# A change to a kernel

A Trainium2 kernel in raw Bass for eight cores. Each change is traced through the code before it is run; then its result is given, and at the end why.

## The inputs

From the reference program:

~~~python
D_MODEL = 1024
BATCH = 4
SEQ = 8192
DEPTH = 1
HEAD_DIM = 64
HEADS_PER_GROUP = 4
DILATED_PATTERNS = ((128, 1), (512, 4), (2048, 16))
N_GROUPS_A = 3
N_HEADS_A = N_GROUPS_A * HEADS_PER_GROUP
ATTN_WIDTH = N_HEADS_A * HEAD_DIM
ATTN_OUT_WIDTH = HEADS_PER_GROUP * HEAD_DIM
ALIBI_SPAN = 8.0
MASK_VALUE = -1e30
CONV_WIDTH = 768
CONV_K = 3
N_BRANCHES = 2
IN_COLS = 3 * ATTN_WIDTH + 3 * CONV_WIDTH + N_BRANCHES * D_MODEL
N_EXPERT_GROUPS = 4
EXPERTS_PER_GROUP = 8
N_EXPERTS = N_EXPERT_GROUPS * EXPERTS_PER_GROUP
TOP_K_WITHIN = 2
EXPERT_FF = 512
RMS_EPS = 1e-6
kernel_name = "hybrid_dilated_attn_shortconv_hmoe_encoder"
def setup_inputs(seed: int = 0) -> dict:
    key = jax.random.key(seed)
    ks = jax.random.split(key, 20)
    f32 = jnp.float32
    D = D_MODEL
    def nrm(k, shape, fan_in):
        return jax.random.normal(k, shape, f32) * (fan_in ** -0.5)
    return {
        "x": jax.random.normal(ks[0], (BATCH, SEQ, D), f32),
        "norm_mix_g": 1.0 + 0.02 * jax.random.normal(ks[1], (DEPTH, D), f32),
        "w_in": nrm(ks[2], (DEPTH, D, IN_COLS), D),
        "b_gate": 0.01 * jax.random.normal(ks[3], (DEPTH, N_BRANCHES * D), f32),
        "conv_w": nrm(ks[4], (DEPTH, CONV_K, CONV_WIDTH), CONV_K),
        "w_attn_out": nrm(ks[5], (DEPTH, ATTN_OUT_WIDTH, D), ATTN_OUT_WIDTH),
        "w_conv_out": nrm(ks[6], (DEPTH, CONV_WIDTH, D), CONV_WIDTH),
        "w_out": nrm(ks[7], (DEPTH, D, D), D),
        "norm_ffn_g": 1.0 + 0.02 * jax.random.normal(ks[8], (DEPTH, D), f32),
        "w_route_group": nrm(ks[9], (DEPTH, D, N_EXPERT_GROUPS), D),
        "b_route_group": 0.01 * jax.random.normal(ks[10], (DEPTH, N_EXPERT_GROUPS), f32),
        "w_route_expert": nrm(ks[11], (DEPTH, D, N_EXPERTS), D),
        "b_route_expert": 0.01 * jax.random.normal(ks[12], (DEPTH, N_EXPERTS), f32),
        "w1": nrm(ks[13], (DEPTH, N_EXPERTS, D, EXPERT_FF), D),
        "w3": nrm(ks[14], (DEPTH, N_EXPERTS, D, EXPERT_FF), D),
        "w2": nrm(ks[15], (DEPTH, N_EXPERTS, EXPERT_FF, D), EXPERT_FF),
        "norm_final_g": 1.0 + 0.02 * jax.random.normal(ks[16], (D,), f32),
    }
~~~

## The kernel

This version passes the check below. Parts that the changes do not touch are left out, as marked.

~~~python
import numpy as np
from contextlib import ExitStack
import concourse.bass as bass
import concourse.mybir as mybir
from concourse.bass_utils import run_bass_kernel_spmd
F32 = mybir.dt.float32
BF16 = mybir.dt.bfloat16
I32 = mybir.dt.int32
AF = mybir.ActivationFunctionType
ALU = mybir.AluOpType
AX = mybir.AxisListType
D = 1024
U = 2048
HALO = 1024
EXT = U + 2 * HALO
NT_EXT = EXT // 128
NT_OWN = U // 128
DIL = (1, 4, 16)
# ... lines 19 to 34 left out
def sl_(start, step, n=128):
    return slice(start, start + (n - 1) * step + 1, step)
# ... lines 37 to 39 left out
class Late:
    def __init__(self, fn):
        self.fn = fn
# ... lines 43 to 48 left out
class Buf:
    __slots__ = ("name", "w", "r", "sem", "cnt", "bar")
    def __init__(self, name, bar=True):
        self.name = name
        self.bar = bar
        self.w = None
        self.r = {}
        self.sem = None
        self.cnt = 0
class Sched:
    CE = ("pe", "act", "dve", "pool")
    ALL = ("pe", "act", "dve", "pool", "sp")
    def __init__(self, nc, es):
        self.nc = nc
        self.es = es
        self.prog = {e: [] for e in self.ALL}
        self.esem = {e: es.enter_context(nc.semaphore("es_" + e)) for e in self.CE}
        self.ecnt = {e: 0 for e in self.CE}
        self.waited = {e: {} for e in self.ALL}
        self.nsem = 0
        self.ninstr = 0
        self.dma_bufs = []
        self.semcache = {}
        self.regs = {}
    def _wait(self, eng, ev):
        if ev is None:
            return
        sem, val = ev
        if eng == "pe" and sem is self.esem["pe"]:
            return
        key = id(sem)
        if self.waited[eng].get(key, 0) >= val:
            return
        self.waited[eng][key] = val
        self.prog[eng].append(("w", None, sem, val))
    def _deps(self, eng, reads, writes):
        for b in reads:
            self._wait(eng, b.w)
        for b in writes:
            self._wait(eng, b.w)
            for ev in list(b.r.values()):
                self._wait(eng, ev)
    def _commit(self, ev, reads, writes):
        sem, val = ev
        for b in reads:
            b.r[id(sem)] = ev
# ... lines 95 to 97 left out
    def op(self, eng, fns, reads=(), writes=()):
        self._deps(eng, reads, writes)
        if not isinstance(fns, (list, tuple)):
            fns = [fns]
        calls = [f(REC) for f in fns]
        for c in calls[:-1]:
            self.prog[eng].append(("i", c, None, 0))
        self.ecnt[eng] += 1
        sem = self.esem[eng]
        self.prog[eng].append(("i", calls[-1], sem, 1))
        ev = (sem, self.ecnt[eng])
        self._commit(ev, reads, writes)
        self.ninstr += len(fns)
        return ev
    def dma(self, q, fn, reads=(), writes=(), sembuf=None):
        self._deps(q, reads, writes)
        b = sembuf
        if b.sem is None:
            if b.name in self.semcache:
                old = self.semcache[b.name]
                b.sem, b.cnt = old.sem, old.cnt
                self.dma_bufs.remove(old)
            else:
                b.sem = self.es.enter_context(self.nc.semaphore("ds%d" % self.nsem))
                self.nsem += 1
            self.semcache[b.name] = b
            self.dma_bufs.append(b)
        b.cnt += 16
        self.prog[q].append(("i", fn(REC), b.sem, 16))
        ev = (b.sem, b.cnt)
        self._commit(ev, reads, writes)
        return ev
    def replay(self, eng, e):
        for kind, c, sem, inc in self.prog[eng]:
            if kind == "w":
                e.wait_ge(sem, inc)
            elif kind == "f":
                c(e)
            else:
# ... lines 137 to 151 left out
                if sem is not None:
                    ins.then_inc(sem, inc)
    def reg(self, e, key, ap, hi, mod=1):
# ... lines 155 to 158 left out
    def run(self, eng, fn, reads=()):
        self._deps(eng, reads, ())
        self.prog[eng].append(("f", fn, None, 0))
    def barrier(self, engs=None, skip=()):
        engs = engs or self.ALL
        for e in engs:
            for x in self.CE:
                if self.ecnt[x] > 0:
                    self._wait(e, (self.esem[x], self.ecnt[x]))
        for b in self.dma_bufs:
            if b.bar and b not in skip:
                for e in engs:
                    self._wait(e, (b.sem, b.cnt))
def build_nc(NU):
    nc = bass.Bass("TRN2", target_bir_lowering=False)
    es_outer = ExitStack()
    with es_outer as es:
        S = Sched(nc, es)
        def din(name, shape):
            return nc.dram_tensor(name, list(shape), F32, kind="ExternalInput").ap()
        x_d = din("x", [NU, EXT, D])
# ... lines 180 to 197 left out
        abias_d = din("abias", [128, 3 * 2 * 4 * 128])
# ... lines 199 to 204 left out
        def sb(name, shape, dt):
            return es.enter_context(nc.sbuf_tensor(name, list(shape), dt))
        ident_bf = sb("ident_bf", [128, 128], BF16)
        ones_bf = sb("ones_bf", [128, 64], BF16)
        g1col = sb("g1col", [128, 8], F32)
        g2col = sb("g2col", [128, 8], F32)
# ... lines 211 to 226 left out
        def view(off, shape, dt):
            n = 1
            for s_ in shape[1:]:
                n *= s_
            esz = 2 if dt == BF16 else 4
            nb = n * esz
            assert off % 4 == 0 and nb % 4 == 0 and off + nb <= ARENA, (off, nb)
            ap = arena[:, off // 4:(off + nb) // 4]
            if dt != F32:
                ap = ap.bitcast(dt)
            if len(shape) == 3:
                ap = ap.rearrange("p (a b) -> p a b", a=shape[1])
            elif len(shape) == 4:
                ap = ap.rearrange("p (a b c) -> p a b c", a=shape[1], b=shape[2])
            return ap
        KB = 1024
        banks = [es.enter_context(nc.psum_tensor("bank%d" % i, [128, 512], F32)) for i in range(8)]
        pb = [Buf("bank%d" % i) for i in range(8)]
# ... lines 245 to 253 left out
        S.dma("pool", lambda e: e.dma_start(out=ident_bf[:, :], in_=ident_d[:, :]), writes=[b_ident], sembuf=b_ident)
        def load_consts():
            for q, b, dst, src in (
# ... lines 257 to 266 left out
                S.dma(q, lambda e, dst=dst, src=src: e.dma_start(out=dst, in_=src), sembuf=b)
            for b in (b_const, b_constp):
                b.w = (b.sem, b.cnt)
        S.op("dve", [lambda e: e.memset(ones_bf[:, :], 1.0), lambda e: e.memset(mhalf[:, :], -0.5)], writes=[b_ones])
        def norm_sq(src_ap, src_bufs, sq_ap, sq_buf, si):
            st = b_stat[si % 64]
            ca = stat_a[:, si % 64:si % 64 + 1]
            S.op("act", lambda e: e.activation(out=sq_ap, in_=src_ap, func=AF.Square, accum_out=ca),
                 reads=src_bufs, writes=[sq_buf, st])
        def norm_rstd(si):
            st = b_stat[si % 64]
            ca = stat_a[:, si % 64:si % 64 + 1]
            cb = stat_b[:, si % 64:si % 64 + 1]
            cc = stat_c[:, si % 64:si % 64 + 1]
            S.op("pool", lambda e: e.tensor_scalar(out=cb, in0=ca, scalar1=1.0 / D, scalar2=1e-6, op0=ALU.mult, op1=ALU.add),
                 reads=[], writes=[st])
            S.op("pool", lambda e: e.tensor_tensor(out=cc, in0=cb, in1=mhalf[:, 0:1], op=ALU.pow), reads=[b_ones], writes=[st])
            return cc, st
        def norm_fin(src_ap, src_bufs, gcol, dst_ap, dst_buf, xn_ap, xn_buf, si, pbank, on_dve=False):
            st = b_stat[si % 64]
            cc = stat_c[:, si % 64:si % 64 + 1]
            if on_dve:
                S.op("dve", lambda e: e.tensor_scalar(out=xn_ap, in0=src_ap, scalar1=cc, scalar2=None, op0=ALU.mult),
                     reads=src_bufs + [st], writes=[xn_buf])
            else:
                S.op("act", lambda e: e.activation(out=xn_ap, in_=src_ap, func=AF.Identity, scale=cc),
                     reads=src_bufs + [st], writes=[xn_buf])
            pt = bank_bf(pbank)
            S.op("pe", [lambda e, c=c: e.transpose(out=pt[:, c, :], in_=xn_ap[:, c * 128:(c + 1) * 128], identity=ident_bf[:, :])
                        for c in range(8)], reads=[xn_buf, b_ident], writes=[pb[pbank]])
            S.op("dve", lambda e: e.tensor_tensor(out=dst_ap, in0=pt[:, :, :], in1=gcol[:, :].unsqueeze(2).to_broadcast([128, 8, 128]), op=ALU.mult),
                 reads=[pb[pbank], b_const], writes=[dst_buf])
        b_wb = Buf("wb", bar=False)
        pc = [0]
        def precast(n):
            if pc[0] >= 3 * NE:
                return
            S._wait("pool", (S.esem["pe"], S.ecnt["pe"]))
            while n > 0 and pc[0] < 3 * NE:
# ... lines 306 to 308 left out
                js = slice(j * 4096, (j + 1) * 4096)
                S.dma("pool", lambda e, ex=ex, js=js: e.dma_start(out=wb_d[ex][:, js], in_=wexp_d[ex][:, js]), sembuf=b_wb)
# ... lines 311 to 340 stand in the diff
            def load_qkv(g):
# ... lines 342 to 372 stand in the diff
            pTs = [view(A3 + i * KB, [128, 512], BF16) for i in range(NSL)]
            Ssb = [view(A3 + 4 * KB + i * 2 * KB, [128, 512], F32) for i in range(NSL)]
            b_pT = [Buf("pT%d" % i) for i in range(NSL)]
# ... lines 376 to 381 stand in the diff
            pbi = 0
            evac_i = 0
            for g in range(3):
                dil = DIL[g]
# ... lines 386 to 392 stand in the diff
                    if evac_i % 2 == 0:
                        S.op("act", lambda e: e.copy(out=dst, in_=src), reads=reads, writes=writes)
                    else:
                        S.op("dve", lambda e: e.tensor_copy(out=dst, in_=src), reads=reads, writes=writes)
                for c in range(2):
# ... lines 398 to 420 stand in the diff
                for i0 in range(0, len(vlist), 2):
                    if i0 == 8:
                        precast(1)
                    bk = pbi % 4
                    pbi += 1
                    pair = vlist[i0:i0 + 2]
# ... lines 427 to 436 stand in the diff
                    evac(v_sb[:, vl0:vl0 + n, :], banks[bk][:, 0:256 * n].rearrange("p (a b) -> p a b", a=n), [pb[bk]], [b_v])
                if g + 1 < 3:
                    load_qkv(g + 1)
# ... lines 440 to 443 left out
                def emit_S(i):
                    r, j, kk = steps[i]
                    kt = j + kk
                    bk = 2 + (i % NSL)
                    ks = HALO + r + dil * (128 * kt - 64) - kbase
                    qs = r + dil * 128 * j
# ... lines 450 to 457 stand in the diff
                    kcol = kbias[:, u * NVT_ALL + vt:u * NVT_ALL + vt + 1]
                    S.op("dve", lambda e: e.tensor_tensor(out=Ssb[sl], in0=banks[bk][:, :], in1=ab_sb[:, g * 2 + kk, :], op=ALU.add),
                         reads=[pb[bk], b_ab], writes=[b_Ssb[sl]])
                    S.op("act", lambda e: e.activation(out=pTs[sl], in_=Ssb[sl], func=AF.Exp, bias=kcol, scale=0.125),
                         reads=[b_Ssb[sl], b_const], writes=[b_pT[sl]])
                def emit_rest(i):
                    r, j, kk = steps[i]
                    kt = j + kk
                    sl = i % NSL
                    vl = vt_local(g, r, kt)
                    nb = 6 + ((i // 2) % 2)
                    fns = []
                    for hp in range(2):
                        for h in (hp, 2 + hp):
                            fns.append(lambda e, h=h, hp=hp, nb=nb: e.matmul(
                                banks[nb][64 * hp:64 * hp + 64, (h // 2) * 128:(h // 2 + 1) * 128], lhsT=v_sb[:, vl, h * 64:(h + 1) * 64],
                                rhs=pTs[sl][:, h * 128:(h + 1) * 128], start=(kk == 0 and h == hp), stop=(kk == 1),
                                skip_group_check=True, tile_position=(0, 64 * hp)))
# ... lines 476 to 481 left out
                    if kk == 1:
                        qs = r + dil * 128 * j
# ... lines 484 to 491 left out
                emit_S(2)
                for i in range(len(steps)):
# ... lines 494 to 500 stand in the diff
            ybT = view(A1, [128, 6, U], BF16)
            b_attn, b_yb = Buf("attn_T"), Buf("ybT")
            def attn_norm(tb):
                blk = slice(tb * 512, (tb + 1) * 512)
# ... lines 505 to 509 left out
            UW = U + 2
            cg_sb = [view(o, [128, 512], F32) for o in (A1 + 44 * KB + 512, A3 + 22 * KB)]
            cge = view(A1 + 46 * KB + 512, [128, 4], F32)
            c1_sb = [view(A1 + 24 * KB + i * 2 * KB, [128, 512], F32) for i in range(2)]
            u_sb = [view(A1 + 28 * KB + i * 8256, [128, UW], F32) for i in range(2)]
            b_cg = [Buf("cg%d" % i) for i in range(2)]
# ... lines 516 to 530 stand in the diff
                      writes=[b_bun[sl][2]], sembuf=b_bun[sl][2])
                S.dma("pool", lambda e: e.dma_start(out=wg_b[sl].rearrange("p a c n -> p (a c n)"), in_=wgt_d[dcol]),
                      writes=[b_bun[sl][0]], sembuf=b_bun[sl][0])
            def conv_in(c, tb, it):
                wv_ = wcv[c % 2]
# ... lines 536 to 542 stand in the diff
                                                      start=(dc == 0), stop=(dc == 7)) for dc in range(8)]
# ... lines 544 to 553 stand in the diff
                S.op("pe", mm(bC, 0, own, 0, 512), reads=[bwv] + hb, writes=[pb[bC]])
                S.op("act", lambda e: e.copy(out=cg_sb[ss], in_=banks[bA][:, :]), reads=[pb[bA]], writes=[b_cg[ss]])
                S.op("dve", lambda e: e.tensor_tensor(out=uu[:, 1 + tb * 512:513 + tb * 512], in0=cg_sb[ss], in1=banks[bB][:, :], op=ALU.mult),
                     reads=[b_cg[ss], pb[bB]], writes=[b_u[c % 2]])
            def conv_out(c, tb, it):
                ss = it % 2
                c1 = c1_sb[ss]
                uu = u_sb[c % 2]
# ... lines 562 to 564 left out
                S.op("dve", lambda e: e.scalar_tensor_tensor(out=c1, in0=uu[:, o + 1:o + 513], scalar=cwcol[:, c, 1:2], in1=c1, op0=ALU.mult, op1=ALU.add),
                     reads=[b_u[c % 2]], writes=[b_c1[ss]])
                S.op("dve", lambda e: e.scalar_tensor_tensor(out=c1, in0=uu[:, o + 2:o + 514], scalar=cwcol[:, c, 2:3], in1=c1, op0=ALU.mult, op1=ALU.add),
# ... lines 568 to 576 stand in the diff
            load_wcv(1)
            S.dma("pool", lambda e: e.dma_start(out=wout_sb.rearrange("p c n -> p (c n)"), in_=wout_d), writes=[b_wout], sembuf=b_wout)
            its = [(c, tb) for c in range(6) for tb in range(4)]
            for it, (c, tb) in enumerate(its):
# ... lines 581 to 584 left out
                conv_in(c, tb, it)
                if it > 0:
# ... lines 587 to 620 stand in the diff
                    S.op("pe", [lambda e, c=c: e.matmul(banks[bYB][:, :], lhsT=wco_b[sl][:, c, :], rhs=ybT[:, c, blk],
                                                        start=(c == 0), stop=(c == 5)) for c in range(6)],
# ... lines 623 to 632 stand in the diff
                    S.op("act", lambda e: e.activation(out=g1s, in_=banks[bG1][:, :], func=AF.Sigmoid, bias=bgate[:, 8 + dcol:9 + dcol]),
                         reads=[pb[bG1], b_const], writes=[b_gt[gs + 1]])
                    S.op("dve", lambda e: e.tensor_tensor(out=g0s, in0=g0s, in1=banks[bYA][:, :], op=ALU.mult),
# ... lines 636 to 673 stand in the diff
                norm_sq(acc[ot], [b_xin[ot]], sq4, b_sq4, ot)
                norm_rstd(ot)
            for ot in range(NT_OWN):
# ... lines 677 to 681 left out
                p4_rest(ot)
                if ot >= 1:
# ... lines 684 to 693 stand in the diff
        w1v = view(KEEP, [128, T], F32)
        w2v = view(KEEP + 128, [128, T], F32)
# ... lines 696 to 699 left out
        off = [0, 0]
        def rv(shape, dt=F32):
# ... lines 702 to 705 left out
            if off[0] + nb > off[1]:
                off[0], off[1] = regions.pop(0)
            assert off[0] + nb <= off[1], (off, nb)
# ... lines 709 to 717 stand in the diff
        c4 = rc[:, 288:292]
        c8 = rc[:, 292:300]
# ... lines 720 to 762 left out
        ek = rv([128, 4])
        cmp6 = rv([128, 5])
# ... lines 765 to 774 stand in the diff
        ring8 = arena[:, :].bitcast(mybir.dt.uint8)
        ring_at = lambda r, o, n: ring8[:, bass.ds(r + 2 * o, 2 * n)].bitcast(BF16)
        regs = {}
        def ring_load(j):
# ... lines 779 to 782 left out
            S.dma("sp", lambda e: e.dma_start(out=Late(lambda: ring_at(regs["ld"][1], 0, WROW)),
                                              in_=Late(lambda: wb_d[bass.ds(regs["ld"][0], 1)].rearrange("a p n -> p (a n)")),
                                              cond=Late(lambda: regs["ld"][2])),
                  reads=[b_wb], writes=[b_ring[j % RING]], sembuf=b_ring[j % RING])
        def gather(j):
            S.dma("pool", lambda e: e.indirect_dma_start(out=xg[j % NXG], out_offset=None, in_=xn_d,
                                                         in_offset=bass.IndirectOffsetOnAxis(ap=tok_i[:, j:j + 1], axis=0),
                                                         bounds_check=Late(lambda: NTOK - 1), oob_is_err=False),
                  reads=[b_tok], writes=[b_xg[j % NXG]], sembuf=b_xg[j % NXG])
        S.op("pool", [lambda e, i=i: e.memset(xg[i], 0.0) for i in range(NXG)], writes=b_xg)
        coarse = logits[:, :, 0:4]
        fine = logits[:, :, 4:36].rearrange("p t (g e) -> p t g e", g=4)
        LG = [b_log]
        def bc(ap, n):
            return ap.unsqueeze(2).to_broadcast([128, T, n])
# ... lines 798 to 860 left out
        dv(lambda e: e.tensor_reduce(out=q6, in_=cmp6, axis=AX.X, op=ALU.add))
        dv(lambda e: e.scalar_tensor_tensor(out=ek[:, 2:3], in0=q6, scalar=-float(RING), in1=ek[:, 2:3], op0=ALU.mult, op1=ALU.add))
        dv(lambda e: e.tensor_scalar(out=ek[:, 2:3], in0=ek[:, 2:3], scalar1=float(2 * WROW), scalar2=None, op0=ALU.mult))
        S.op("dve", lambda e: e.tensor_copy(out=tab_i, in_=ek), reads=[b_r], writes=[b_tab])
        S.barrier(("sp", "dve", "pool"))
        NEARLY = 3
        for j in range(NEARLY):
            ring_load(j)
        for hf in range(2):
            dv(lambda e, hf=hf: e.tensor_tensor(out=Sv[:, hf * 16:(hf + 1) * 16, :], in0=banks[hf][:, :].rearrange("p (t e) -> p t e", e=NE),
# ... lines 871 to 910 left out
        dv(lambda e: e.tensor_tensor(out=w1v, in0=pg, in1=sg, op=ALU.mult), (), [b_gate])
# ... lines 912 to 918 stand in the diff
        hid = [view(o2 + 4 * KB + i * KB, [128, 512], BF16) for i in range(2)]
        b_hid = [Buf("hid%d" % i) for i in range(2)]
        hT2 = [view(o2 + 6 * KB + i * KB, [128, 4, 128], BF16) for i in range(2)]
        b_hT2 = [Buf("hT2%d" % i) for i in range(2)]
# ... lines 923 to 929 stand in the diff
            S.op("pe", [lambda e, c=c: e.transpose(out=pt[:, c, :], in_=xv[:, c * 128:(c + 1) * 128], identity=ident_bf[:, :]) for c in range(8)],
                 reads=[b_xg[j % NXG], b_ident], writes=[pb[0]])
# ... lines 932 to 952 left out
        def m_down(j):
            for hf in range(2):
                bk = 4 + 2 * (j % 2) + hf
# ... lines 956 to 964 left out
            S.dma("pool", lambda e: e.indirect_dma_start(out=z_d, out_offset=bass.IndirectOffsetOnAxis(ap=tok2_i[:, j:j + 1], axis=0),
                                                         in_=ys[j % NYS], in_offset=None, bounds_check=Late(lambda: 2 * NTOK - 1), oob_is_err=False),
                  reads=[b_ys[j % NYS], b_tok], sembuf=b_ys[j % NYS])
# ... lines 968 to 986 left out
        S.barrier()
        gF = view(0, [128, D], F32)
        b_gF = Buf("gF")
        S.dma("sp", lambda e: e.dma_start(out=gF, in_=gf_d.partition_broadcast(128)), writes=[b_gF], sembuf=b_gF)
# ... lines 991 to 999 left out
        def c_load(t):
            i = t % NC_
            S.dma("sp", lambda e: e.dma_start(out=xrs[i], in_=x1_d[t * 128:(t + 1) * 128, :]), writes=[b_xr[i]], sembuf=b_xr[i])
            S.dma("sp", lambda e: e.dma_start(out=yas[i].rearrange("p k d -> p (k d)"), in_=z_d[t * 256:(t + 1) * 256, :].rearrange("(p k) d -> p (k d)", k=2)),
                  writes=[b_ya[i]], sembuf=b_ya[i])
# ... lines 1005 to 1015 left out
        for t in range(T):
            if t + 1 < T:
                c_add(t + 1)
            sl = t % 4
# ... lines 1020 to 1022 left out
            S.dma("sp", lambda e, t=t, sl=sl: e.dma_start(out=out_d[t * 128:(t + 1) * 128, :], in_=ost[sl]),
                  reads=[b_ost[sl]], sembuf=b_ost[sl])
            if t + NC_ - 1 < T:
                c_load(t + NC_ - 1)
        for b in S.dma_bufs:
            S._wait("sp", (b.sem, b.cnt))
# ... lines 1029 to 1058 left out
def key_bias(unit_start, seq_len):
    kb = np.zeros((128, NVT_ALL), dtype=np.float32)
    p = np.arange(128)
    for g in range(3):
        dil = DIL[g]
# ... lines 1064 to 1114 left out
        for uu in range(NU):
# ... lines 1116 to 1126 left out
    if NU not in _NC_CACHE:
# ... lines 1128 to 1146 left out
~~~

## The check

Each version is built for the chip and then run in the instruction-level simulator with its race detector on. The run must end, and the outputs must be finite and agree with the reference within bounds. A version can fail by a data race, a semaphore race, a deadlock, NaN or inf, wrong values, a read of memory that it has not written, or a refusal by the build. The simulator fills memory that was never written with NaN and refuses most reads of bytes that still belong to an earlier tile.

## Change 1, to the kernel above

~~~diff
--- before.py
+++ after.py
@@ -311,30 +311,44 @@
             b_wb.w = (b_wb.sem, b_wb.cnt)
         logits = view(198 * KB, [128, NTT, 36], F32)
         b_log = Buf("logits")
+        A1 = 64 * KB
+        A3 = 160 * KB
         NXS = 8
-        xts = [view(64 * KB + i * 4 * KB, [128, D], F32) for i in range(NXS)]
+        hT = view(0, [128, 8, EXT], BF16)
+        b_hT = [Buf("hT%d" % t) for t in range(8)]
         b_xt = [Buf("xt%d" % i) for i in range(NXS)]
-        late_st = []
-        def p1_dma(u, t):
-            S.dma("sp", lambda e: e.dma_start(out=xts[t % NXS], in_=x_d[u, t * 128:(t + 1) * 128, :]),
-                  writes=[b_xt[t % NXS]], sembuf=b_xt[t % NXS])
+        b_xn = [Buf("xn%d" % i) for i in range(4)]
+        b_sq = Buf("sq")
+        b_xin = [Buf("xin%d" % i) for i in range(7)]
+        b_xn4 = [Buf("xn4_%d" % i) for i in range(5)]
+        def hcol(u, c):
+            return (c + 2048 * u) % EXT
+        def hbuf(u, c0, n):
+            c = hcol(u, c0)
+            return b_hT[c // 512:(c + n - 1) // 512 + 1]
+        class P1:
+            def __init__(self, u, t0, tiles, xts, bxt, xns, bxn, sq, banks_, si0, dve_odd):
+                self.u, self.t0, self.n = u, t0, tiles
+                self.xts, self.bxt, self.xns, self.bxn, self.sq = xts, bxt, xns, bxn, sq
+                self.banks, self.si0, self.dve_odd = banks_, si0, dve_odd
+            def dma(self, i):
+                if i < self.n:
+                    xt, b, t, u = self.xts[i % len(self.xts)], self.bxt[i % len(self.xts)], self.t0 + i, self.u
+                    S.dma("sp", lambda e: e.dma_start(out=xt, in_=x_d[u, t * 128:(t + 1) * 128, :]), writes=[b], sembuf=b)
+            def stat(self, i):
+                if i < self.n:
+                    k = i % len(self.xts)
+                    norm_sq(self.xts[k], [self.bxt[k]], self.sq, b_sq, self.si0 + i)
+                    norm_rstd(self.si0 + i)
+            def fin(self, i):
+                k, m = i % len(self.xts), i % len(self.xns)
+                c = hcol(self.u, (self.t0 + i) * 128)
+                norm_fin(self.xts[k], [self.bxt[k]], g1col, hT[:, :, c:c + 128], b_hT[c // 512], self.xns[m], self.bxn[m],
+                         self.si0 + i, self.banks[i % len(self.banks)], on_dve=self.dve_odd and i % 2 == 1)
         for u in range(NU):
-            if u > 0:
-                S.barrier(skip=late_st)
-            hT = view(0, [128, 8, EXT], BF16)
-            b_hT = [Buf("hT%d" % t) for t in range(8)]
-            xns = [view(108 * KB + i * 2 * KB, [128, D], BF16) for i in range(2)]
-            b_xn = [Buf("xn%d" % i) for i in range(2)]
-            sq = view(124 * KB, [128, D], BF16)
-            b_sq = Buf("sq")
-            if u == 0:
-                for t in range(NXS - 1):
-                    p1_dma(u, t)
-                    if t == 3:
-                        load_consts()
             A1 = 64 * KB
             A3 = 160 * KB
-            wqkv = view(A1 + 48 * KB, [128, 3, 8, 256], BF16)
+            wqkv = view(A1 + 16 * KB, [128, 3, 8, 256], BF16)
             b_wqkv = [Buf("wqkv_%d" % j) for j in range(3)]
             ab_sb = view(A3 + 12 * KB, [128, 6, 512], F32)
             b_ab = Buf("abias")
@@ -342,31 +356,34 @@
                 for j in range(3):
                     S.dma("pool", lambda e, j=j, g=g: e.dma_start(out=wqkv[:, j, :, :].rearrange("p c n -> p (c n)"), in_=wqkv_d[g][j]),
                           writes=[b_wqkv[j]], sembuf=b_wqkv[j])
-            load_qkv(0)
             if u == 0:
+                p1 = P1(0, 0, NT_EXT, [view(128 * KB + i * 4 * KB, [128, D], F32) for i in range(NXS)], b_xt,
+                        [view(96 * KB + i * 2 * KB, [128, D], BF16) for i in range(4)], b_xn, view(104 * KB, [128, D], BF16), (0, 1, 2, 3), 0, True)
+                for t in range(NXS - 1):
+                    p1.dma(t)
+                    if t == 3:
+                        load_consts()
                 S.op("dve", lambda e: e.memset(ones_sq[:, :], 1.0), writes=[b_rc2])
-            for t in range(2):
-                norm_sq(xts[t], [b_xt[t]], sq, b_sq, t)
-                norm_rstd(t)
-            for t in range(NT_EXT):
-                if t + NXS - 1 < NT_EXT:
-                    p1_dma(u, t + NXS - 1)
-                if t + 2 < NT_EXT:
-                    norm_sq(xts[(t + 2) % NXS], [b_xt[(t + 2) % NXS]], sq, b_sq, t + 2)
-                    norm_rstd(t + 2)
-                norm_fin(xts[t % NXS], [b_xt[t % NXS]], g1col, hT[:, :, t * 128:(t + 1) * 128], b_hT[t // 4],
-                         xns[t % 2], b_xn[t % 2], t, t % 2, on_dve=(t % 2 == 1))
-                if t == NT_EXT - NXS:
-                    S.dma("sp", lambda e: e.dma_start(out=ab_sb, in_=abias_d.rearrange("p (a b) -> p a b", a=6)), writes=[b_ab], sembuf=b_ab)
-            S.barrier()
-            if u == 0:
+                for t in range(2):
+                    p1.stat(t)
+                for t in range(NT_EXT):
+                    p1.dma(t + NXS - 1)
+                    p1.stat(t + 2)
+                    p1.fin(t)
+                    if t == 8:
+                        S._wait("pool", (S.esem["pe"], S.ecnt["pe"]))
+                        load_qkv(0)
+                S.barrier()
                 S.op("dve", [lambda e: e.tensor_copy(out=Lb[:, :], in_=rc[:, 0:128]), lambda e: e.tensor_copy(out=iob[:, :], in_=rc[:, 128:256])],
                      reads=[b_const], writes=[b_rc2])
-            q_sb = view(A1, [128, 2, 2, U], BF16)
-            k_sb = view(A1 + 16 * KB, [128, 2, EXT], BF16)
-            v_sb = view(A1 + 32 * KB, [128, 32, 256], BF16)
+            else:
+                b_wqkv = b_wqkv_next
+                S.barrier(skip=b_xin + b_xn4)
+            q_sb = view(A1, [128, 2, U], BF16)
+            k_sb = view(A1 + 28 * KB, [128, 2, EXT], BF16)
+            v_sb = view(A1 + 44 * KB, [128, 32, 256], BF16)
             b_q, b_k, b_v = Buf("q"), Buf("k"), Buf("v")
-            S.op("dve", [lambda e: e.memset(q_sb[64:128, :, 0, :], 0.0), lambda e: e.memset(q_sb[0:64, :, 1, :], 0.0)], writes=[b_q])
+            S.dma("sp", lambda e: e.dma_start(out=ab_sb, in_=abias_d.rearrange("p (a b) -> p a b", a=6)), writes=[b_ab], sembuf=b_ab)
             acc_od = view(128 * KB, [128, 4, U], F32)
             b_acc_od = Buf("acc_od")
             NSL = 4
@@ -376,6 +393,10 @@
             b_Ssb = [Buf("Ssb%d" % i) for i in range(NSL)]
             wcv = [view(A3 + 24 * KB + i * 6 * KB, [128, 3, 8, 128], BF16) for i in range(2)]
             b_wcv = [Buf("wcv%d" % i) for i in range(2)]
+            if u > 0:
+                for b in b_xin + b_xn4:
+                    for d in (b_q, b_k, b_wcv[0]):
+                        d.r[id(b.sem)] = (b.sem, b.cnt)
             def load_wcv(c):
                 S.dma("pool", lambda e: e.dma_start(out=wcv[c % 2].rearrange("p j c n -> p (j c n)"), in_=wcv_d[c]),
                       writes=[b_wcv[c % 2]], sembuf=b_wcv[c % 2])
@@ -386,7 +407,8 @@
                 bw = b_wqkv
                 kbase = HALO - 64 * dil
                 klen = U + 128 * dil
-                kblocks = [(kbase + o, min(512, klen - o)) for o in range(0, klen, 512)]
+                kcuts = [kbase, 2048, kbase + klen] if u > 0 else [kbase, kbase + klen]
+                kblocks = [(o, min(512, hi - o)) for lo, hi in zip(kcuts, kcuts[1:]) for o in range(lo, hi, 512)]
                 def evac(dst, src, reads, writes):
                     nonlocal evac_i
                     evac_i += 1
@@ -398,23 +420,23 @@
                     for tb in range(4):
                         bk = pbi % 4
                         pbi += 1
-                        t0 = HALO + tb * 512
+                        t0 = hcol(u, HALO + tb * 512)
                         S.op("pe", [lambda e, dc=dc, bk=bk, c=c, t0=t0: e.matmul(banks[bk][:, :], lhsT=wqkv[:, 0, dc, c * 128:(c + 1) * 128],
                                                                               rhs=hT[:, dc, t0:t0 + 512], start=(dc == 0), stop=(dc == 7))
                                     for dc in range(8)], reads=[bw[0], b_hT[t0 // 512]], writes=[pb[bk]])
-                        S.op("act", lambda e: e.copy(out=q_sb[0:64, c, 0, tb * 512:(tb + 1) * 512], in_=banks[bk][0:64, :]), reads=[pb[bk]], writes=[b_q])
-                        S.op("dve", lambda e: e.tensor_copy(out=q_sb[64:128, c, 1, tb * 512:(tb + 1) * 512], in_=banks[bk][64:128, :]), reads=[pb[bk]], writes=[b_q])
+                        evac(q_sb[:, c, tb * 512:(tb + 1) * 512], banks[bk][:, :], [pb[bk]], [b_q])
                 precast(1)
                 for c in range(2):
                     if c == 1:
                         precast(1)
-                    for t0, kn in kblocks:
+                    for e0, kn in kblocks:
                         bk = pbi % 4
                         pbi += 1
+                        t0 = hcol(u, e0)
                         S.op("pe", [lambda e, dc=dc, bk=bk, c=c, t0=t0, kn=kn: e.matmul(banks[bk][:, 0:kn], lhsT=wqkv[:, 1, dc, c * 128:(c + 1) * 128],
                                                                               rhs=hT[:, dc, t0:t0 + kn], start=(dc == 0), stop=(dc == 7))
                                     for dc in range(8)], reads=[bw[1]] + b_hT[t0 // 512:(t0 + kn - 1) // 512 + 1], writes=[pb[bk]])
-                        evac(k_sb[:, c, t0 - kbase:t0 - kbase + kn], banks[bk][:, 0:kn], [pb[bk]], [b_k])
+                        evac(k_sb[:, c, e0 - kbase:e0 - kbase + kn], banks[bk][:, 0:kn], [pb[bk]], [b_k])
                 nkt = NVT[g] // dil
                 vlist = [(r, kt) for r in range(dil) for kt in range(nkt)]
                 precast(1)
@@ -427,10 +449,17 @@
                     fns = []
                     for pi, (r, kt) in enumerate(pair):
                         s0 = HALO + r + dil * (128 * kt - 64)
-                        for dc in range(8):
-                            fns.append(lambda e, dc=dc, bk=bk, pi=pi, s0=s0: e.matmul(
-                                banks[bk][:, pi * 256:(pi + 1) * 256], lhsT=hT[:, dc, sl_(s0, dil)],
-                                rhs=wqkv[:, 2, dc, :], start=(dc == 0), stop=(dc == 7)))
+                        if u > 0 and s0 < 2048 <= s0 + 127 * dil:
+                            parts = [(hcol(u, s0), 0, 64), (hcol(u, s0 + 64 * dil), 64, 64)]
+                            assert s0 + 63 * dil < 2048 <= s0 + 64 * dil
+                        else:
+                            parts = [(hcol(u, s0), 0, 128)]
+                        for h0, po, pn in parts:
+                            kw = {} if pn == 128 else dict(tile_position=(0, po), skip_group_check=True)
+                            for dc in range(8):
+                                fns.append(lambda e, dc=dc, bk=bk, pi=pi, h0=h0, po=po, pn=pn, kw=kw: e.matmul(
+                                    banks[bk][po:po + pn, pi * 256:(pi + 1) * 256], lhsT=hT[:, dc, sl_(h0, dil, pn)],
+                                    rhs=wqkv[:, 2, dc, :], start=(dc == 0), stop=(dc == 7), **kw))
                     S.op("pe", fns, reads=[bw[2]] + b_hT, writes=[pb[bk]])
                     vl0 = vt_local(g, pair[0][0], pair[0][1])
                     n = len(pair)
@@ -450,8 +479,9 @@
                     fns = []
                     for h in range(4):
                         fns.append(lambda e, h=h, bk=bk, ks=ks, qs=qs: e.matmul(
-                            banks[bk][:, h * 128:(h + 1) * 128], lhsT=k_sb[:, h // 2, sl_(ks, dil)],
-                            rhs=q_sb[:, h // 2, h % 2, sl_(qs, dil)], start=True, stop=True))
+                            banks[bk][:, h * 128:(h + 1) * 128], lhsT=k_sb[64 * (h % 2):64 * (h % 2) + 64, h // 2, sl_(ks, dil)],
+                            rhs=q_sb[64 * (h % 2):64 * (h % 2) + 64, h // 2, sl_(qs, dil)], start=True, stop=True,
+                            tile_position=(64 * (h % 2), 0), skip_group_check=True))
                     S.op("pe", fns, reads=[b_k, b_q], writes=[pb[bk]])
                     sl = i % NSL
                     vt = VT_OFF[g] + vt_local(g, r, kt)
@@ -494,7 +524,7 @@
                     if i + 3 < len(steps):
                         emit_S(i + 3)
                     emit_rest(i)
-                    if i % 10 == 9:
+                    if i % 8 == 7:
                         precast(1)
             S.barrier()
             attn_T = view(A3, [128, 2, U], BF16)
@@ -516,15 +546,16 @@
             b_cge = Buf("cge")
             b_u = [Buf("u%d" % i) for i in range(2)]
             b_c1 = [Buf("c1_%d" % i) for i in range(2)]
-            bo = [A3 + 8 * KB, A3 + 15 * KB, A3 + 24 * KB, A3 + 31 * KB]
-            b_bun = [[Buf("bun%d_%d" % (i, j)) for j in range(3)] for i in range(4)]
+            NBU = 3
+            bo = [A3 + 8 * KB, A3 + 15 * KB, A3 + 24 * KB]
+            b_bun = [[Buf("bun%d_%d" % (i, j)) for j in range(3)] for i in range(NBU)]
             wg_b = [view(o, [128, 2, 8, 128], BF16) for o in bo]
             wao_b = [view(o + 4 * KB, [128, 2, 128], BF16) for o in bo]
             wco_b = [view(o + 4 * KB + 512, [128, 6, 128], BF16) for o in bo]
             wout_sb = view(A1 + 47 * KB, [128, 8, D], BF16)
             b_wout = Buf("wout")
             def load_bundle(dcol):
-                sl = dcol % 4
+                sl = dcol % NBU
                 S.dma("pool", lambda e: e.dma_start(out=wao_b[sl].rearrange("p c n -> p (c n)"), in_=wao_d[dcol]),
                       writes=[b_bun[sl][1]], sembuf=b_bun[sl][1])
                 S.dma("pool", lambda e: e.dma_start(out=wco_b[sl].rearrange("p c n -> p (c n)"), in_=wco_d[dcol]),
@@ -536,7 +567,7 @@
                 bwv = b_wcv[c % 2]
                 ss = it % 2
                 bA, bB, bC = ss, 2 + ss, 4 + ss
-                t0 = HALO + tb * 512
+                t0 = hcol(u, HALO + tb * 512)
                 hb = [b_hT[t0 // 512]]
                 def mm(bk, j, rhs_of, c0, c1):
                     return [lambda e, dc=dc: e.matmul(banks[bk][:, c0:c1], lhsT=wv_[:, j, dc, :], rhs=rhs_of(dc),
@@ -544,10 +575,14 @@
                 own = lambda dc: hT[:, dc, t0:t0 + 512]
                 uu = u_sb[c % 2]
                 if tb == 0:
-                    edge = lambda dc: hT[:, dc, HALO - 1:HALO + U + 1:U + 1]
-                    S.op("pe", mm(6, 1, edge, 0, 2) + mm(6, 2, edge, 2, 4), reads=[bwv, b_hT[1], b_hT[6]], writes=[pb[6]])
+                    cl, cr = hcol(u, HALO - 1), hcol(u, HALO + U)
+                    c0_, st_ = min(cl, cr), abs(cr - cl)
+                    edge = lambda dc: hT[:, dc, c0_:c0_ + st_ + 1:st_]
+                    S.op("pe", mm(6, 1, edge, 0, 2) + mm(6, 2, edge, 2, 4), reads=[bwv, b_hT[cl // 512], b_hT[cr // 512]], writes=[pb[6]])
                     S.op("act", lambda e: e.copy(out=cge[:, 0:2], in_=banks[6][:, 0:2]), reads=[pb[6]], writes=[b_cge])
-                    S.op("dve", lambda e: e.tensor_tensor(out=uu[:, 0:UW:UW - 1], in0=cge[:, 0:2], in1=banks[6][:, 2:4], op=ALU.mult),
+                    il = 0 if cl < cr else 1
+                    S.op("dve", [lambda e: e.tensor_tensor(out=uu[:, 0:1], in0=cge[:, il:il + 1], in1=banks[6][:, 2 + il:3 + il], op=ALU.mult),
+                                 lambda e: e.tensor_tensor(out=uu[:, UW - 1:UW], in0=cge[:, 1 - il:2 - il], in1=banks[6][:, 3 - il:4 - il], op=ALU.mult)],
                          reads=[b_cge, pb[6]], writes=[b_u[c % 2]])
                 S.op("pe", mm(bA, 1, own, 0, 512), reads=[bwv] + hb, writes=[pb[bA]])
                 S.op("pe", mm(bB, 2, own, 0, 512), reads=[bwv] + hb, writes=[pb[bB]])
@@ -568,9 +603,8 @@
                      reads=[b_u[c % 2]], writes=[b_c1[ss]])
                 S.op("dve", lambda e: e.tensor_tensor(out=ybT[:, c, o:o + 512], in0=c1, in1=banks[4 + ss][:, :], op=ALU.mult),
                      reads=[b_c1[ss], pb[4 + ss]], writes=[b_yb])
-            NXI = 11
-            b_xin = [Buf("xin%d" % i) for i in range(NXI)]
-            acc = [view(128 * KB + i * 4 * KB, [128, D], F32) for i in range(8)] + [view(96 * KB + i * 4 * KB, [128, D], F32) for i in range(3)]
+            NXI = 7
+            acc = [view(o * KB, [128, D], F32) for o in (96, 100, 104, 64, 68, 72, 76)]
             def load_xin(ot):
                 S.dma("sp", lambda e: e.dma_start(out=acc[ot % NXI], in_=x_d[u, HALO + ot * 128:HALO + (ot + 1) * 128, :]),
                       writes=[b_xin[ot % NXI]], sembuf=b_xin[ot % NXI])
@@ -587,34 +621,44 @@
                     conv_out(*its[it - 1], it - 1)
                 if 4 <= it < 8:
                     attn_norm(it - 4)
-                if it % 2 == 1 and it < 22:
+                if it % 2 == 1:
                     precast(1)
             conv_out(*its[-1], len(its) - 1)
             S.barrier()
-            def mcol(tok):
-                return tok if tok < 1024 else 3072 + (tok - 1024)
+            mrg = view(128 * KB, [128, 8, U], BF16)
+            if u + 1 < NU:
+                xm = [view((96 + 4 * i) * KB, [128, D], F32) for i in range(3)]
+                xs_ = [view(o * KB, [128, D], BF16) for o in (108, 182)]
+                sqm = view(191 * KB, [128, D], BF16)
+                p1 = P1(u + 1, 16, 8, xm, b_xt[0:3], xs_, b_xn[0:2], sqm, (7,), 32, False)
+                for i in range(3):
+                    p1.dma(i)
             b_mrg = [Buf("mrg%d" % i) for i in range(4)]
             gts = [view(A1 + 24 * KB + i * 2 * KB, [128, 512], F32) for i in range(4)]
             b_gt = [Buf("gt%d" % i) for i in range(4)]
             it4 = 0
             load_bundle(2)
             for dcol in range(8):
-                sl = dcol % 4
-                if dcol + 3 < 8:
-                    load_bundle(dcol + 3)
+                sl = dcol % NBU
+                if 2 <= dcol + 2 < 8 and dcol > 0:
+                    load_bundle(dcol + 2)
                 for tb in range(4):
-                    if tb % 2 == 1:
+                    if tb == 1 or (tb == 3 and dcol < 4):
                         precast(1)
-                    if tb == 2:
-                        for ot in ((dcol, dcol + 8) if dcol < NXI - 8 else (dcol,)):
-                            load_xin(ot)
                     blk = slice(tb * 512, (tb + 1) * 512)
-                    oblk = slice(HALO + tb * 512, HALO + (tb + 1) * 512)
-                    mc = mcol(tb * 512)
-                    ps = 4 * (it4 % 2)
+                    ob0 = hcol(u, HALO + tb * 512)
+                    oblk = slice(ob0, ob0 + 512)
                     gs = 2 * (it4 % 2)
+                    bYA, bYB, bG0, bG1 = [(4 * it4 + i) % 7 for i in range(4)]
+                    if u + 1 < NU and it4 < 24:
+                        if it4 % 3 == 0:
+                            p1.stat(it4 // 3)
+                        if it4 % 3 == 2:
+                            p1.fin(it4 // 3)
+                            p1.dma(it4 // 3 + 3)
+                    if it4 in (26, 28, 30):
+                        load_xin((it4 - 26) // 2)
                     it4 += 1
-                    bYA, bYB, bG0, bG1 = ps, ps + 1, ps + 2, ps + 3
                     S.op("pe", [lambda e, h=h: e.matmul(banks[bYA][:, :], lhsT=wao_b[sl][:, h, :], rhs=attn_T[:, h, blk],
                                                         start=(h == 0), stop=(h == 1)) for h in range(2)],
                          reads=[b_bun[sl][1], b_attn], writes=[pb[bYA]])
@@ -623,10 +667,10 @@
                          reads=[b_bun[sl][2], b_yb], writes=[pb[bYB]])
                     S.op("pe", [lambda e, dc=dc: e.matmul(banks[bG0][:, :], lhsT=wg_b[sl][:, 0, dc, :], rhs=hT[:, dc, oblk],
                                                           start=(dc == 0), stop=(dc == 7)) for dc in range(8)],
-                         reads=[b_bun[sl][0], b_hT[2 + tb]], writes=[pb[bG0]])
+                         reads=[b_bun[sl][0], b_hT[ob0 // 512]], writes=[pb[bG0]])
                     S.op("pe", [lambda e, dc=dc: e.matmul(banks[bG1][:, :], lhsT=wg_b[sl][:, 1, dc, :], rhs=hT[:, dc, oblk],
                                                           start=(dc == 0), stop=(dc == 7)) for dc in range(8)],
-                         reads=[b_bun[sl][0], b_hT[2 + tb]], writes=[pb[bG1]])
+                         reads=[b_bun[sl][0], b_hT[ob0 // 512]], writes=[pb[bG1]])
                     g0s, g1s = gts[gs], gts[gs + 1]
                     S.op("act", lambda e: e.activation(out=g0s, in_=banks[bG0][:, :], func=AF.Sigmoid, bias=bgate[:, dcol:dcol + 1]),
                          reads=[pb[bG0], b_const], writes=[b_gt[gs]])
@@ -636,38 +680,42 @@
                          reads=[pb[bYA]], writes=[b_gt[gs]])
                     S.op("dve", lambda e: e.tensor_tensor(out=g1s, in0=g1s, in1=banks[bYB][:, :], op=ALU.mult),
                          reads=[pb[bYB]], writes=[b_gt[gs + 1]])
-                    S.op("dve", lambda e: e.tensor_tensor(out=hT[:, dcol, mc:mc + 512], in0=g0s, in1=g1s, op=ALU.add),
+                    S.op("dve", lambda e: e.tensor_tensor(out=mrg[:, dcol, blk], in0=g0s, in1=g1s, op=ALU.add),
                          reads=[b_gt[gs], b_gt[gs + 1]], writes=[b_mrg[tb]])
             S.barrier()
             h2T = [view(A3 + i * 2 * KB, [128, 8, 128], BF16) for i in range(3)]
             b_h2T = [Buf("h2T%d" % i) for i in range(3)]
-            xns4 = [view(A3 + 6 * KB + i * 2 * KB, [128, D], BF16) for i in range(3)]
-            sq4 = view(A3 + 16 * KB, [128, D], BF16)
-            b_xn4 = [Buf("xn4_%d" % i) for i in range(3)]
-            b_sq4 = Buf("sq4")
+            xns4 = [view(o * KB, [128, D], BF16) for o in (184, 186, 188, 193, 195)]
+            sq4 = view(191 * KB, [128, D], BF16)
+            b_sq4 = b_sq
             def p4_wout(ot):
-                mc = mcol(ot * 128)
                 for half in range(2):
                     bk = (ot % 2) * 2 + half
                     hs = slice(half * 512, (half + 1) * 512)
-                    S.op("pe", [lambda e, dcol=dcol: e.matmul(banks[bk][:, :], lhsT=hT[:, dcol, mc:mc + 128],
+                    S.op("pe", [lambda e, dcol=dcol: e.matmul(banks[bk][:, :], lhsT=mrg[:, dcol, ot * 128:(ot + 1) * 128],
                                                               rhs=wout_sb[:, dcol, hs], start=(dcol == 0), stop=(dcol == 7))
                                 for dcol in range(8)], reads=[b_mrg[ot // 4], b_wout], writes=[pb[bk]])
                     S.op("dve", lambda e: e.tensor_tensor(out=acc[ot % NXI][:, hs], in0=banks[bk][:, :], in1=acc[ot % NXI][:, hs], op=ALU.add),
                          reads=[pb[bk]], writes=[b_xin[ot % NXI]])
             def p4_rest(ot):
-                i = ot % 3
-                norm_fin(acc[ot % NXI], [b_xin[ot % NXI]], g2col, h2T[i], b_h2T[i], xns4[i], b_xn4[i], ot, 4 + ot % 2)
+                i = ot % 5
+                norm_fin(acc[ot % NXI], [b_xin[ot % NXI]], g2col, h2T[ot % 3], b_h2T[ot % 3], xns4[i], b_xn4[i], ot, 4 + ot % 2)
                 r0 = u * U + ot * 128
                 S.dma("sp", lambda e: e.dma_start(out=xn_d[r0:r0 + 128, :], in_=xns4[i]), reads=[b_xn4[i]], sembuf=b_xn4[i])
                 S.dma("sp", lambda e: e.dma_start(out=x1_d[r0:r0 + 128, :], in_=acc[ot % NXI]), reads=[b_xin[ot % NXI]], sembuf=b_xin[ot % NXI])
             def p4_router(ot):
-                bk = 6 + (ot % 2)
+                bk = 7
                 S.op("pe", [lambda e, dc=dc: e.matmul(banks[bk][:, 0:36], lhsT=h2T[ot % 3][:, dc, :], rhs=wr_bf[:, dc, :],
                                                       start=(dc == 0), stop=(dc == 7)) for dc in range(8)],
                      reads=[b_h2T[ot % 3], b_constp], writes=[pb[bk]])
                 S.op("dve", lambda e: e.tensor_tensor(out=logits[:, u * NT_OWN + ot, :], in0=banks[bk][:, 0:36], in1=br_bc[:, :], op=ALU.add),
                      reads=[pb[bk], b_const], writes=[b_log])
+            for ot in range(3, NXI):
+                load_xin(ot)
+            if u + 1 < NU:
+                p1 = P1(u + 1, 24, 8, [view((166 + 4 * i) * KB, [128, D], F32) for i in range(4)], b_xt[0:4], xs_, b_xn[0:2], sqm, (6,), 40, False)
+                for i in range(4):
+                    p1.dma(i)
             for ot in range(3):
                 p4_wout(ot)
             for ot in range(2):
@@ -684,10 +732,16 @@
                     p4_router(ot - 1)
                 if ot >= 1 and ot + NXI - 1 < NT_OWN:
                     load_xin(ot + NXI - 1)
-                if u + 1 < NU and 6 <= ot < 6 + NXS - 1:
-                    p1_dma(u + 1, ot - 6)
+                if u + 1 < NU:
+                    if ot % 2 == 0:
+                        p1.stat(ot // 2)
+                    else:
+                        p1.fin(ot // 2)
+                        p1.dma(ot // 2 + 4)
+                    if ot == 6:
+                        b_wqkv = b_wqkv_next = [Buf("wqkv_%d" % j) for j in range(3)]
+                        load_qkv(0)
             p4_router(NT_OWN - 1)
-            late_st = b_xin + b_xn4
         assert pc[0] == 3 * NE
         T = NTT
         KEEP = 196 * KB
@@ -709,9 +763,9 @@
             v = view(off[0], shape, dt)
             off[0] += nb
             return v
-        regions = [(72 * KB, 111 * KB), (120 * KB, 174 * KB)]
+        regions = [(128 * KB, 160 * KB), (80 * KB, 92 * KB), (92 * KB, 128 * KB), (160 * KB, 178 * KB)]
         NXG = 4
-        xg = [view(174 * KB + i * 2 * KB, [128, D], BF16) for i in range(NXG)]
+        xg = [view(184 * KB + i * 2 * KB, [128, D], BF16) for i in range(NXG)]
         b_xg = [Buf("xg%d" % i, bar=False) for i in range(NXG)]
         iota = rc[:, 128:256]
         j128 = rc[:, 256:288]
@@ -765,10 +819,13 @@
         q6 = rv([128, 1])
         slot_f = rv([128, 2, T])
         slot_i = rv([128, 2, T], I32)
+        while regions[0][0] < 92 * KB:
+            regions.pop(0)
         off[0] = off[1]
         Boh = rv([128, T, 128], BF16)
         Aoh = rv([128, T, 3, NTK], BF16)
         Boh2 = rv([128, T, 128], BF16)
+        off[0] = off[1]
         Aoh2 = rv([128, T, 3, NTK], BF16)
         b_ring = [Buf("ring%d" % i, bar=False) for i in range(RING)]
         WB = 2 * WROW
@@ -912,7 +969,7 @@
         dv(lambda e: e.tensor_tensor(out=w2v, in0=pg, in1=w1v, op=ALU.subtract), (), [b_gate])
         S.barrier()
         o2 = RING * WROW * 2
-        xT = [view(182 * KB + i * 2 * KB, [128, 8, 128], BF16) for i in range(3)]
+        xT = [view(168 * KB + i * 2 * KB, [128, 8, 128], BF16) for i in range(3)]
         b_xT = [Buf("xT%d" % i) for i in range(3)]
         sas = [view(o2 + i * 2 * KB, [128, 512], F32) for i in range(2)]
         b_sa = [Buf("sa%d" % i) for i in range(2)]
@@ -923,7 +980,7 @@
         NYS = 4
         ys = [view(o2 + 8 * KB + i * 4 * KB, [128, D], F32) for i in range(NYS)]
         b_ys = [Buf("ys%d" % i) for i in range(NYS)]
-        assert o2 + 24 * KB <= 174 * KB
+        assert o2 + 24 * KB <= 168 * KB
         def m_xT(j):
             pt = bank_bf(0)
             xv = xg[j % NXG]
~~~

### Trace

1. The diff, hunk by hunk.
- Setup: `hT`, `b_hT`, `b_xn`, `b_sq`, `b_xin` (7) and `b_xn4` (5) become common to both units; `hcol` wraps columns; class `P1` (dma, stat, fin) replaces `p1_dma`.
- Unit 0: x tiles at 128 to 160 KB, xn at 96, sq at 104, banks 0 to 3; `wqkv` moves to 80 KB and loads at t == 8.
- Attention layout: `q_sb` loses its zero-padded axis (64 to 72), `k_sb` 92, `v_sb` 108; the `ab_sb` load moves; a barrier with a skip, plus injected `d.r` entries.
- K, V and S: blocks cut at 2048, V split into column halves, S by 64-row tiles.
- Conv: three bundle slots, wrapped edge, seven `acc` buffers at 96, 100, 104, 64, 68, 72, 76.
- Merge: `mrg` at 128, banks modulo 7, next-unit P1 tiles interleaved, `load_xin` at it4 26, 28, 30.
- Phase 4: new xn4 slots, router in bank 7, second P1 run in bank 6, early `load_qkv(0)`.
- MoE: regions, `xg`, `xT` and an assert move.

2. Column wrap. For u = 1, `hcol` sends ext column 0 to 2048, 2047 to 4095 and 2048 to 0. Unit 0's ext columns 2048 to 4095 thus serve as unit 1's first half, if a core's units are consecutive; the host slicing is left out. New tiles 16 to 23 land in hT 0 to 1023, and 24 to 31 in 1024 to 2047. Unit 0's gates in the merge read 1024 to 3071, so the first run is disjoint, and the second begins after the barrier, when W_out reads `mrg`. This closes.

3. Does a V tile straddle 2048 unevenly? dil 1: s0 = 960 + 128*kt, kt = 8 gives 1984, and 1984 + 63 = 2047. dil 4: kt = 2 gives 1792 + r; + 252 = 2044 + r, at most 2047; the second half starts at 2048 + r. dil 16: r + 2032 is at most 2047, no straddle. The split writes partitions 0 to 63 and 64 to 127 with `tile_position=(0, po)`, so each start touches its own quadrants. Closed by the assert `s0 + 63 * dil < 2048 <= s0 + 64 * dil`.

4. The S matmul now takes K = 64 with `tile_position=(64 * (h % 2), 0)`. Heads 0 and 1 use row tiles 0 and 64, and both write all 128 partitions of `banks[bk]`, at columns 0 and 128. No wait lies between them, since `fns` is one list. The Trainium skill's PSUM page says that TensorE writes from different row tiles into one bank and quadrant collide and need synchronisation by software. That is a chip hazard in `emit_S` of the first unit. Whether this simulator's detector models it does not follow from the code, so it stays open.

5. Attention memory for u = 1: q 64 to 72, wqkv 80 to 92, k 92 to 108, v 108 to 124, ab 172 to 184, wcv 184 to 196. The barrier skips `b_xin + b_xn4`, whose x1 and xn stores may still be reading 64 to 80, 96 to 108, 184 to 190 and 193 to 197. q and k get `d.r[id(b.sem)]`, as does wcv[0]. wcv[1] (190 to 196) overlaps xn4 slots 3 and 4 without an entry; its load, `load_wcv(1)`, follows the full `S.barrier()` after attention. This closes. The ab load at 172 overlaps the second P1's x buffers and xs_[1], all covered by the unskipped `b_xt` and engine waits.

6. Early `load_qkv(0)` at ot == 6 writes 80 to 92. In phase 4 `acc` holds 64 to 80 and 96 to 108, and wout 111 to 127; gts (88 to 96) ended at the barrier. `b_wqkv = b_wqkv_next` carries the events over. Closed.

7. Merge space: attn_T 160 to 168; each bundle is 4096 + 512 + 1536 = 6144 bytes, at 168, 175 and 184; xs_ at 108 and 182; sqm 191 to 193. No overlap. load_bundle(3) comes at dcol = 1 into slot 0, after dcol 0's reads, and `b_bun` orders it. Banks run 0 to 6, with 7 for P1. Closed.

8. Merge P1 buffers: `xm` sits at 96, 100 and 104 KB, tracked by `b_xt[0:3]`. `acc[0..2]` sits at the same 96, 100 and 104 KB, tracked by `b_xin[0..2]`. Who orders `load_xin(0)` after the last P1 reads?
- Preload: dma(0), dma(1), dma(2).
- it4 = 0: stat(0). it4 = 2: fin(0), dma(3) into xm[0], which waits on `b_xt[0]`'s readers.
- it4 = 11: fin(3), then dma(6) into xm[0].
- it4 = 14: fin(4), then dma(7) into xm[1], which waits on ScalarE's fin(4) read.
- it4 = 17, 20 and 23: dma(8), dma(9) and dma(10) do nothing, by `if i < self.n` with n = 8.
- it4 = 18: stat(6) reads xm[0]; it4 = 20: fin(6) reads it again. it4 = 21 and 23: stat(7) and fin(7) read xm[1].
- it4 = 26: `load_xin(0)` writes acc[0] at 96 KB, with `writes=[b_xin[ot % NXI]]` only.

9. The sp program after dma(7) is therefore load_xin(0), load_xin(1), load_xin(2). `_deps` looks at b_xin[0].w and b_xin[0].r. In unit 0 these buffers have had no DMA and no reader: the event is None, the dict empty, and no wait is appended. The position it4 = 26 in the Python loop is only emission order; sp does not follow PE or ScalarE. `precast` waits on the pool queue, not on sp. The last wait sp has passed covers ScalarE's fin(4), which comes before stat(6) at it4 = 18 in ScalarE's order. So sp may start the write of 96 KB while ScalarE has yet to read tile 6 there.

10. Could the tile 6 DMA itself order the later one? No: dma(6) and load_xin(0) are on sp with different semaphores, and nothing on sp waits for `b_xt[0]`. The DMA page of the Trainium skill says that DMAs on one queue are not ordered in completion and that dependence needs a wait on the semaphore. The two writes of 96 to 100 KB are unordered, as are the write and the two activations. The same holds for acc[1] against tile 7 at 100 KB, and for acc[2] at 104 KB against tile 5 in xm[2], whose stat(5) at it4 = 15 and fin(5) at 17 follow fin(4). The barrier after the merge comes after all three issues.

11. Is this path taken? BATCH * SEQ / U = 4 * 8192 / 2048 = 16 units over eight cores, two each, so u = 0 satisfies `u + 1 < NU`. Unit 1's merge has no P1, so there only the preceding barrier matters, and it closes.

12. Remaining places. Phase 4's load_xin(3..6) write 64 to 80 after the barrier that ended ybT's use. The second P1 x buffers, 166 to 182, clear h2T at 160 to 166. xT at 168 to 174 starts above o2 + 24 KB by the assert, and xg at 184 to 192 clears the regions up to 178. RING and WROW are left out, so the ring's end rests on that assert.

13. Ranking. The missing order between `load_xin` at it4 26, 28 and 30 and the P1 buffers under the same bytes exists on every schedule; tile 6's data may also be replaced by unit 0's residual rows, giving wrong halo values. A race detector should report it before any comparison. The row-tile writes into one bank in `emit_S` come earlier in program order and fall in the same class if modelled. The forecast is a data race.

Verdict before the run: it fails with a data race (chance of passing: 4 in 100).

### Result

The version failed with a data race.

~~~text
PsumBankConflict: PSUM bank conflict (core 0): PE WRITE(bank2) and the earlier PE WRITE(bank2) both use PSUM bank 2, partitions 0-31, and nothing orders them: the earlier instruction is PE instruction #537 and engine PE is only synchronized with PE instructions through #536. PSUM collision: two Tensor Engine matmuls from different row tiles (stationary operands at SBUF partitions 0 and 64, tiling mode 64x128) write the same PSUM bank quadrant (partitions 0-127 and 0-127) without ordering. The PE array runs different row tiles of one tiling mode concurrently; on trn2 this is NRT error 1004 (PSUM_COLLISION) at 4 or more fp32 columns per matmul and silently wrong sums at 1-2 columns.
Prior Instruction I-654 :  PE Matmult out=[dt.float32@bank2_set:[[512, 128], [1, 128]]] in=[dt.bfloat16@arena_set+32768:[[103680, 64], [1, 128]], dt.bfloat16@arena_set+47104:[[103680, 64], [1, 128]]] start_tensor_calc=True stop_tensor_calc=True tile_size=(64, 128) tile_position=(0, 0) 
Current Instruction I-655 :  PE Matmult out=[dt.float32@bank2_set+128:[[512, 128], [1, 128]]] in=[dt.bfloat16@arena_set+6668288:[[103680, 64], [1, 128]], dt.bfloat16@arena_set+6682624:[[103680, 64], [1, 128]]] start_tensor_calc=True stop_tensor_calc=True tile_size=(64, 128) tile_position=(64, 0) 
~~~

## Trying a fix

Step 4 found this fault: PE #537 (I-654), `tile_position=(0, 0)`, and I-655, `tile_position=(64, 0)`, both write bank 2. A repair must wait between row tiles. Steps 8 to 10 describe a second race to mend. Likewise, `xg` now overlies `xns4` and `sq4`; its Pool memset has no printed wait for them.

~~~diff
--- before.py
+++ after.py
@@ -478,10 +478,12 @@
                     qs = r + dil * 128 * j
                     fns = []
-                    for h in range(4):
+                    for h in (0, 2, 1, 3):
                         fns.append(lambda e, h=h, bk=bk, ks=ks, qs=qs: e.matmul(
                             banks[bk][:, h * 128:(h + 1) * 128], lhsT=k_sb[64 * (h % 2):64 * (h % 2) + 64, h // 2, sl_(ks, dil)],
                             rhs=q_sb[64 * (h % 2):64 * (h % 2) + 64, h // 2, sl_(qs, dil)], start=True, stop=True,
                             tile_position=(64 * (h % 2), 0), skip_group_check=True))
-                    S.op("pe", fns, reads=[b_k, b_q], writes=[pb[bk]])
+                    S.op("pe", fns[:2], reads=[b_k, b_q], writes=[pb[bk]])
+                    S.prog["pe"].append(("w", None, S.esem["pe"], S.ecnt["pe"]))
+                    S.op("pe", fns[2:], reads=[b_k, b_q], writes=[pb[bk]])
                     sl = i % NSL
                     vt = VT_OFF[g] + vt_local(g, r, kt)
@@ -658,5 +660,8 @@
                             p1.dma(it4 // 3 + 3)
                     if it4 in (26, 28, 30):
-                        load_xin((it4 - 26) // 2)
+                        xi = (it4 - 26) // 2
+                        if u + 1 < NU:
+                            b_xin[xi].r.update(b_xt[xi].r)
+                        load_xin(xi)
                     it4 += 1
                     S.op("pe", [lambda e, h=h: e.matmul(banks[bYA][:, :], lhsT=wao_b[sl][:, h, :], rhs=attn_T[:, h, blk],
@@ -847,4 +852,5 @@
                                                          bounds_check=Late(lambda: NTOK - 1), oob_is_err=False),
                   reads=[b_tok], writes=[b_xg[j % NXG]], sembuf=b_xg[j % NXG])
+        S.barrier(("pool",))
         S.op("pool", [lambda e, i=i: e.memset(xg[i], 0.0) for i in range(NXG)], writes=b_xg)
         coarse = logits[:, :, 0:4]
~~~

Heads 0 and 2 now complete before heads 1 and 3 start, and the direct wait avoids the PE exemption in `_wait`. The residual loads inherit the ScalarE readers of `xm`, and Pool waits before clearing `xg`. All three waits look back in program order, so they add no cycle. Memory and the 96 precasts stay unchanged. The main risk is another alias between the new layout and left-out routing lines. Chance of passing: 72 in 100.

The patched version passed the check.

The patched version passes; it was not run on a chip. It cures the collision by making row tile 64 wait until row tile 0's matmuls complete, and gives up their overlap within a step. "A repair must wait between row tiles" is too strict: separate banks or quadrants for the two row tiles would also remove the collision. "no printed wait for them" is false for `sq4`: `norm_rstd` makes Pool wait for each `norm_sq`. For `xns4` it guesses at left-out lines. No run tested the `b_xin` or `xg` hunk alone, so neither is proven.

## Why change 1 failed

The rule, given by the message and the Trainium skill's PSUM page, is that different row tiles of one tiling mode may not write one bank and quadrant unordered; disjoint columns do not help. Before the change, K was 128 and the padded `q_sb` zeroed the other head, so there was one row tile and queue order was enough. A chip would be harmed: error 1004 comes at 4 or more fp32 columns, and each matmul here writes 128.

The trace in hindsight. The verdict rested mainly on another cause. Step 4 described the reported collision correctly, but left it open as to the checker; the result settles that the detector models it.

One step is false. Step 13 says tile 6's loss would be "giving wrong halo values": the first P1 run starts at tile 16, so i = 6 is tile 22, ext columns 2816 to 2943, inside unit 1's own 1024 to 3071.

The second fault, `load_xin` against `xm` in steps 8 to 10, holds on recount: dma(7) follows fin(4), while stat(6) and fin(6) come at it4 = 18 and 20. No run reported it. The patched version lacks it, since it copies the reader events of `b_xt[xi]` into `b_xin[xi].r`; the write of `xm` is covered through those readers.

Step 12 checked `xg` at 184 to 192 KB against the regions, but not against the `xns4` slots at 184, 186 and 188 KB, whose stores to `xn_d` may still be reading. Whether left-out lines already order them is open. Step 2 also touched left-out lines.

To carry over. When matmuls run on different row tiles, here those at partitions 0 and 64, check that concurrent tiles write different PSUM banks or quadrants, or that a wait stands between them; disjoint columns and one engine's program order are not enough.
